# A change to a kernel

A Trainium2 kernel in raw Bass. Each change is traced through the code before it is run; then its result is given, and at the end why.

## The inputs

From the reference program:

~~~python
D_MODEL = 1024
BATCH = 1
SEQ = 512
DEPTH = 2
A_HEADS = 4
A_DK = 64
A_DV = 64
B_HEADS = 8
B_GROUPS = 2
B_HPG = B_HEADS // B_GROUPS
B_DH = 64
C_HEADS = 4
C_DH = 64
MIX_WIDTH = A_HEADS * A_DV + B_HEADS * B_DH + C_HEADS * C_DH
D_FF = 4 * D_MODEL
ROPE_THETA = 500000.0
ROT_DIM = B_DH // 4
EPS = 1e-6
NEG_BIG = -1e30
POS_BIG = 1e30
TINY = 1e-30
HGRN_CHUNK = 64
CMP_BLOCK = 32
CMP_STRIDE = 16
CMP_HIDDEN = 128
SEL_BLOCK = 64
SEL_TOPK = 16
WINDOW = 512
NSA_QBLOCK = 64
FOX_QBLOCK = 128
IN_SPLIT = (
    A_HEADS * A_DK, A_HEADS * A_DK, A_HEADS * A_DV, A_HEADS * A_DV,
    B_HEADS * B_DH,
    B_GROUPS * B_DH, B_GROUPS * B_DH,
    B_GROUPS * B_DH, B_GROUPS * B_DH,
    B_GROUPS * B_DH, B_GROUPS * B_DH,
    3 * B_HEADS,
    C_HEADS * C_DH, C_HEADS * C_DH, C_HEADS * C_DH, C_HEADS,
)
IN_WIDTH = sum(IN_SPLIT)
GRID_W = 64
Q_BLOCK = 128
A_HEAD_DIM = 64
A_ROT = A_HEAD_DIM // 4
A_Q = A_HEADS * 2 * A_HEAD_DIM
A_K = A_HEADS * 2 * A_HEAD_DIM
B_NOPE = 64
def setup_inputs(seed=0):
    out = dict(first_inputs(seed))
    for name, value in second_inputs(seed + 1).items():
        if name != "x":
            out[name + "_2"] = value
    return out
def setup_inputs(seed=0):
    import zlib
    import numpy as np
    out = dict(_drawn_inputs(seed))
    spreads = {}
    factors = {'hgrn_lb_logits': 2.873,
     'hgrn_onorm_g': 4.092,
     'nsa_qn_g': 8.0,
     'nsa_kn_g': 8.0,
     'nsa_cmp_pos': 5.445,
     'fox_qn_g': 5.579,
     'fox_kn_g': 6.067,
     'fox_fb': 27.41,
     'even_lam_q1_2': 7.242,
     'even_lam_k1_2': 8.0,
     'even_lam_q2_2': 8.0,
     'even_lam_k2_2': 6.391,
     'even_subln_g_2': 33.202,
     'even_q_norm_g_2': 8.0,
     'even_w_uq_2': 2.927,
     'even_kv_norm_g_2': 8.0,
     'odd_rel_bias_2': 43.86,
     'b_router_group_2': 6.918,
     'b_router_expert_2': 20.98}
    for name, (base, spread) in spreads.items():
        noise = np.random.default_rng([zlib.crc32(name.encode()), seed]).standard_normal(out[name].shape)
        drawn = base * np.exp(spread * noise) if base else spread * noise
        out[name] = jnp.asarray(drawn.astype(out[name].dtype))
    for name, factor in factors.items():
        out[name] = (out[name] * factor).astype(out[name].dtype)
    return out
~~~

## The kernel

This version passes the check below. Parts that the changes do not touch are left out, as marked.

~~~python
import math
from contextlib import ExitStack
import concourse.bass as bass
from concourse import mybir
F32 = mybir.dt.float32
F32R = mybir.dt.float32r
U32 = mybir.dt.uint32
ALU = mybir.AluOpType
ACT = mybir.ActivationFunctionType
AX = mybir.AxisListType
ADD, SUB, MUL, MAX, MIN = ALU.add, ALU.subtract, ALU.mult, ALU.max, ALU.min
NEG = -1e30
TINY = 1e-30
S, D = 512, 1024
# ... lines 15 to 19 left out
ALPHA = 4 ** 0.25
# ... lines 21 to 26 left out
NCONST = _o
# ... lines 28 to 58 left out
    tok = 2 * (128 * np.arange(4)[None, :, None] + p[:, None, None]) + np.arange(2)[None, None, :]
# ... lines 60 to 87 left out
    reciprocal = tensor_copy = memset = bn_stats = bn_aggr = max = max_index = tensor_single_scalar = _none
# ... lines 89 to 91 left out
        self.S, self.real, self.e, self.seen = S, real, Null(), {}
# ... lines 93 to 95 left out
    def wait_ge(self, name, *key):
        sig = self.S[name]
        if self.counting:
            return
        value = sig.at[key]
        if self.seen.get(name, 0) < value:
            self.seen[name] = value
            self.real.wait_ge(sig.h, value)
# ... lines 104 to 110 left out
    def then(self, name, inst, *key):
        key = key or ("step", self.S[name].n)
        inst.then_inc(*self.S[name](*key))
        self.wait_ge(name, *key)
# ... lines 115 to 121 left out
def bc(ap, axis, n):
    a = ap.unsqueeze(axis)
    sh = list(a.shape)
    sh[axis] = n
    return a.broadcast_to(sh)
# ... lines 127 to 131 left out
def mm(e, out, pairs, start=True, stop=True, skip=False):
# ... lines 133 to 136 left out
class Kern:
    def __init__(self, nc, ctx, A, out, scr):
        self.nc, self.A, self.out, self.xd, self.yd, self.tab = nc, A, out, scr["xd"], scr["yd"], scr["tab"]
        self.total = 52900
# ... lines 141 to 145 left out
        self.bank = [ctx.enter_context(nc.psum_tensor(f"ps{i}", [128, 512], F32)) for i in range(8)]
        self.osem = {n: ctx.enter_context(nc.semaphore("over_" + n)) for n in
                     ("idx", "w", "row", "gath", "turn", "xt", "up", "sig", "v", "down", "y", "out")}
        self.S = Sigs(nc, ctx)
        self.pe, self.dve, self.act = Eng(self.S, nc.tensor), Eng(self.S, nc.vector), Eng(self.S, nc.scalar)
        self.pool, self.sp = Eng(self.S, nc.gpsimd), Eng(self.S, nc.sync)
        self.top = self.pieces = 0
        self.layout()
    def m(self, off, n, parts=128, p0=0):
# ... lines 155 to 161 stand in the diff
        return self.rounded[off, n][:, :]
    def halves(self, off):
        return [self.r(off + 2048 * i, 2048).rearrange("p (k n) -> p k n", k=4) for i in range(2)]
    def block(self, off):
        hs = self.halves(off)
        return lambda kk: hs[kk // 4][:, kk % 4, :]
# ... lines 168 to 172 left out
    def layout(self):
        self.X = self.m(self.alloc(4096), 4096).rearrange("p (t n) -> p t n", t=4)
        self.HTo = self.alloc(4096)
        self.HT = self.m(self.HTo, 4096).rearrange("p (k n) -> p k n", k=8)
        self.slots = [self.alloc(4096) for _ in range(3)]
        self.spare = self.alloc(4096)
# ... lines 179 to 182 left out
        self.ident = const("ident")
# ... lines 184 to 196 left out
        A = self.A
        pairs = [(self.m(co, NCONST), A["c_main"])]
# ... lines 199 to 224 left out
        self.chunks, self.where, self.before, self.freed = weight_chunks(self.A), {}, {}, {}
# ... lines 226 to 252 left out
        sp = self.sp
# ... lines 254 to 273 left out
def dram_chunk(src, k, cols, parts=128):
    c0, n = cols
# ... lines 276 to 331 left out
        self.K, self.S, self.name, self.prev = K, K.S, name, prev.name if prev else None
# ... lines 333 to 348 left out
        K = self.K
# ... lines 350 to 358 left out
        K, S = self.K, self.S
# ... lines 360 to 369 left out
        K = self.K
# ... lines 371 to 376 left out
        K, S = self.K, self.S
# ... lines 378 to 398 left out
class Turn(Stage):
    def __init__(self, K, name, prev, lo, src=None, gain=None, scratch=0):
        self.lo, self.src, self.gain, self.scratch = lo, src, gain, scratch
        super().__init__(K, name, prev)
    def setup(self):
        K = self.K
# ... lines 405 to 416 left out
        K, S = self.K, self.S
# ... lines 418 to 432 left out
        K, S = self.K, self.S
# ... lines 434 to 453 left out
        def high(u):
            act.wait_ge("nx_gain", self.name, u)
            act.e.activation(self.place(self.hr, u), self.gained(u), ACT.Copy).then_inc(*S["nx_hi"](self.name, u))
# ... lines 457 to 462 left out
    def dve(self, dve):
        K, S = self.K, self.S
# ... lines 465 to 481 left out
        v.reciprocal(self.ss, self.ss).then_inc(*S["nx_norm"](self.name, "rec"))
# ... lines 483 to 489 left out
        def low(u):
            dve.wait_ge("nx_hi", self.name, u)
            v.tensor_tensor(self.place(self.lr, u), self.gained(u), self.place(self.hr, u).bitcast(F32),
                            SUB).then_inc(*S["nx_lo"](self.name, u))
# ... lines 494 to 498 left out
class Job:
    def __init__(self, mode, n, chunk, hi, lo, group, first=True, last=True, acts=None, dves=None):
        self.mode, self.n, self.chunk, self.hi, self.lo = mode, n, chunk, hi, lo
        self.group, self.first, self.last, self.acts, self.dves = group, first, last, acts, dves
class Dense(Stage):
    DEPTH = 4
    BANKS = ("dn_ev_a", "dn_ev_v")
    def __init__(self, K, name, prev, jobs, entered=None):
        self.jobs, self.entered = jobs, entered or (prev.name if prev else None)
        super().__init__(K, name, prev)
    def setup(self):
        K = self.K
# ... lines 511 to 513 left out
        for i, (job, kk) in enumerate(self.plan):
            if kk == 7:
                K.frees(job.chunk, "dn_lo", self.p0 + i)
    def piece(self, i):
        K = self.K
        job, kk = self.plan[i]
# ... lines 520 to 522 left out
    def acc(self, job, j):
        return self.K.bank[4 * (job.group % 2) + j]
    def pe(self, pe):
        S = self.S
        pe.wait_end(self.entered)
        for i, (job, kk) in enumerate(self.plan):
            pe.wait_ge("dn_lo", self.p0 + i)
            if kk == 0 and job.first and job.group >= 2:
                for j in range(4):
                    pe.wait_any(self.BANKS, self.name, job.group - 2, j)
            _, wh, wl = self.piece(i)
            self.ready(pe, job, kk)
            xh, xl = job.hi(kk), job.lo(kk)
# ... lines 536 to 542 stand in the diff
            r.then_inc(*S["dn_mm"](self.p0 + i))
            self.pe_beside(pe, i)
    def act(self, act):
        for i in range(3):
            self.high(act, i)
        act.wait_end(self.entered)
        for i, (job, kk) in enumerate(self.plan):
# ... lines 550 to 556 left out
    def high(self, act, i):
        job, kk = self.plan[i]
        w, wh, _ = self.piece(i)
        self.K.wait_weights(act, job.chunk)
        if self.p0 + i >= 4:
            act.wait_ge("dn_mm", self.p0 + i - 4)
        act.e.activation(wh, w, ACT.Copy).then_inc(*self.S["dn_hi"](self.p0 + i))
# ... lines 564 to 567 left out
        for i, (job, kk) in enumerate(self.plan):
# ... lines 569 to 575 left out
    def low(self, dve, i):
        w, wh, wl = self.piece(i)
        dve.wait_ge("dn_hi", self.p0 + i)
        dve.e.tensor_tensor(wl, w, wh.bitcast(F32), SUB).then_inc(*self.S["dn_lo"](self.p0 + i))
# ... lines 580 to 588 left out
        K = self.K
        K.load_weights(K.names.index(self.jobs[-1].chunk))
def copies(dst, view=lambda ps: ps):
    def acts(act, st, job, j, ps):
        if j % 2 == 0:
            act.e.activation(dst(j), view(ps), ACT.Copy).then_inc(*st.S["dn_ev_a"](st.name, job.group, j))
# ... lines 595 to 598 left out
def adds(K, n, alpha=None):
    def dves(dve, st, job, j, ps):
        x = K.X[:, j, 512 * n:512 * n + 512]
        if alpha is None:
            r = dve.e.tensor_tensor(x, x, ps, ADD)
        else:
            r = dve.e.scalar_tensor_tensor(x, x, alpha, ps, MUL, ADD)
        r.then_inc(*st.S["dn_ev_v"](st.name, job.group, j))
    return {"dves": dves}
def head_norm(K, act, dve, name, key, x, n, d, gain, sq, ss):
    S, e = K.S, (act or dve).e
# ... lines 610 to 636 left out
        base = K.L0
        self.l = l
        self.PJ = K.m(base, 4 * 2588).rearrange("p (t n) -> p t n", t=4)
        self.MIXo = base + 4 * 2588
        self.MIX = K.m(self.MIXo, 4096).rearrange("p (t n) -> p t n", t=4)
# ... lines 642 to 647 left out
        self.F = F
        hi, lo = K.block(K.HTo), K.block(F.MIXo)
        jobs = []
        for g, c0 in enumerate(PROJ):
# ... lines 652 to 661 left out
        F, S = self.F, self.S
# ... lines 663 to 670 left out
        F, K, v, jj = self.F, self.K, dve.e, j - 2
# ... lines 672 to 687 left out
        K, F = self.K, self.F
# ... lines 689 to 693 left out
        for g, c0 in enumerate(PROJ):
# ... lines 695 to 707 left out
        K, units, going = self.K, self.units(), []
# ... lines 709 to 733 left out
        self.K, self.F, self.S, self.sid = K, F, K.S, ("np", F.l)
# ... lines 735 to 745 left out
        self.hr = K.m(H0 + 1104, 256).rearrange("p (g i n) -> p g i n", g=2, i=4)
# ... lines 747 to 753 left out
        K, S, l = self.K, self.S, self.F.l
# ... lines 755 to 760 left out
        K, F, S, l = self.K, self.F, self.S, self.F.l
# ... lines 762 to 820 left out
        K, F, S, l = self.K, self.F, self.S, self.F.l
# ... lines 822 to 847 left out
        K, F, S, l, v = self.K, self.F, self.S, self.F.l, dve.e
# ... lines 849 to 913 left out
        self.F, self.N = F, N
        super().__init__(K, name, prev)
    def setup(self):
        K, F = self.K, self.F
        M, W = F.MIXo, F.W
        self.pairs = ((F.T1, F.Kt), tuple(K.m(M + 1024 * i, 1024).rearrange("p (j n) -> p j n", j=2) for i in range(2)))
# ... lines 920 to 927 left out
        K, F, S, sid = self.K, self.F, self.S, self.name
# ... lines 929 to 976 left out
        F, S, sid = self.F, self.S, self.name
# ... lines 978 to 995 left out
        K = self.K
# ... lines 997 to 1000 left out
        F, S, sid, v = self.F, self.S, self.name, dve.e
# ... lines 1002 to 1018 left out
        K, F, S, sid, v = self.K, self.F, self.S, self.name, dve.e
# ... lines 1020 to 1066 left out
class Unit:
    def __init__(self, q, k, nk, mask, v, dv, group, col, first, last, ready=None):
        self.q, self.k, self.nk, self.mask, self.v, self.dv = q, k, nk, mask, v, dv
        self.group, self.col, self.first, self.last, self.ready = group, col, first, last, ready
class Attention(Stage):
    SB, TB, OB = (0, 1, 2), (3, 4), (5, 6, 7)
    def rings(self, off):
        K = self.K
        self.Sb, self.Eb, self.Tb, self.Mb = (
            [K.m(off + 512 * i, 512) for i in r] for r in (range(3), range(3, 7), range(7, 10), range(10, 12)))
    SIZE = 12 * 512
# ... lines 1078 to 1082 left out
    def out(self, g):
        return self.K.bank[self.OB[g % len(self.OB)]]
# ... lines 1085 to 1088 left out
    def dve_first(self, dve):
        pass
    def bias(self, dve, u):
        return self.units[u].mask
    def finish(self, dve, g):
        pass
    def pe_step(self, pe, u):
        pass
    def act_step(self, act, u):
        pass
    def pe(self, pe):
        K, S, sid = self.K, self.S, self.name
# ... lines 1101 to 1124 left out
    def act(self, act):
        K, S, sid = self.K, self.S, self.name
        act.wait_end(self.prev)
        self.act_first(act)
        for ph, u in lagged(len(self.units), 0, 2):
            w = self.units[u]
            if ph == 0:
# ... lines 1132 to 1136 left out
                act.e.activation(self.Eb[u % 4][:, 0:w.nk], src[:, 0:w.nk], ACT.Exp, bias=self.negm(u),
                                 scale=-1.0 if w.mask is not None else 1.0,
# ... lines 1139 to 1145 left out
    def dve(self, dve):
        K, S, sid, v = self.K, self.S, self.name, dve.e
        dve.wait_end(self.prev)
        self.dve_first(dve)
        for ph, u in lagged(len(self.units), 0, 2, 6):
            w = self.units[u]
            if ph == 0:
                s = K.bank[self.SB[u % 3]][:, 0:w.nk]
                if w.mask is not None:
                    m = self.bias(dve, u)
                    dve.wait_ge("at_qk", sid, u)
# ... lines 1157 to 1160 left out
                else:
                    dve.wait_ge("at_qk", sid, u)
                    r = v.tensor_reduce(self.negm(u), s, AX.X, MAX, negate=True)
                r.then_inc(*S["at_max"](sid, u))
# ... lines 1165 to 1175 left out
class Pair:
    def __init__(self, terms, nk, mask, v, group, col, end):
        self.terms, self.nk, self.mask, self.v, self.group, self.col, self.end = terms, nk, mask, v, group, col, end
def three(qh, ql, kh, kl):
    return (qh, kh), (ql, kh), (qh, kl)
class Pairs(Stage):
    RINGS = 14 * 512
    def rings(self, off, scores=0, turned=4, exps=8):
        K = self.K
# ... lines 1185 to 1194 left out
    def turn_bank(self, h):
        return self.K.bank[4 + h]
    def out(self, g):
        return self.K.bank[6 + g % 2]
    def pe_first(self, pe):
        pass
    def act_first(self, act):
# ... lines 1202 to 1207 stand in the diff
        return self.pairs[p].mask[h]
    def weight(self, dve, p):
        r = self.sums(p)
        dve.then("pa_w", dve.e.reciprocal(r, r))
    def pe(self, pe):
        K, S, sid = self.K, self.S, self.name
        pe.wait_end(self.prev)
        self.pe_first(pe)
        opened = set()
# ... lines 1217 to 1222 stand in the diff
                for i in range(3):
                    for h in range(2):
                        q, k = w.terms[h][i]
                        r = pe.e.matmul(self.score_bank(p, h)[:, 0:w.nk], q, k, start=i == 0, stop=i == 2)
                        if i == 2:
                            r.then_inc(*S["pa_qk"](sid, p, h))
# ... lines 1229 to 1240 stand in the diff
                        pe.wait_ge("pa_lo", sid, w.group - 2)
                    first = not self.pe_group(pe, w.group)
                    opened.add(w.group)
                else:
                    first = False
                pe.wait_ge("pa_ea", sid, p)
                pe.wait_ge("pa_ev", sid, p)
# ... lines 1248 to 1254 left out
    def act(self, act):
        K, S, sid = self.K, self.S, self.name
        act.wait_end(self.prev)
        self.act_first(act)
        for ph, p in lagged(len(self.pairs), 0, 2, 4):
            w = self.pairs[p]
            if ph == 0:
                for h in range(2):
                    act.wait_ge("pa_max", sid, p, h)
                    if p >= 3:
                        act.wait_ge("pa_turn", sid, p - 3, h)
                    act.e.activation(self.Eb[p % 3][h][:, 0:w.nk], self.Sb[p % 2][h][:, 0:w.nk], ACT.Exp,
                                     bias=self.negm(p, h), scale=-1.0,
                                     accum_out=self.sums(p, h)).then_inc(*S["pa_exp"](sid, p, h))
            elif ph == 1:
                act.wait_ge("pa_turn", sid, p, 0)
                if p >= 2:
# ... lines 1272 to 1277 stand in the diff
    def dve(self, dve):
        K, S, sid, v = self.K, self.S, self.name, dve.e
        dve.wait_end(self.prev)
        self.dve_first(dve)
        for ph, p in lagged(len(self.pairs), 0, 1, 2, 4):
            w = self.pairs[p]
            if ph == 0:
                for h in range(2):
# ... lines 1286 to 1289 left out
                    v.tensor_tensor_reduce(self.Sb[p % 2][h][:, 0:w.nk], self.score_bank(p, h)[:, 0:w.nk],
                                           m[:, 0:w.nk], -1.0, 3e38, ADD, MIN,
                                           self.negm(p, h)).then_inc(*S["pa_max"](sid, p, h))
# ... lines 1293 to 1298 left out
            elif ph == 2:
                dve.wait_ge("pa_turn", sid, p, 1)
                if p >= 2:
# ... lines 1302 to 1311 stand in the diff
        super().__init__(K, name, prev)
    def setup(self):
        K, F, N = self.K, self.F, self.N
        self.rings(F.W)
        self.SUM = K.m(K.HTo + 3072 + 256, 128)
# ... lines 1317 to 1319 left out
        self.hr, self.lr = K.halves(K.HTo), K.halves(F.MIXo)
        self.pairs = []
        for i in range(4):
            for t in range(4):
                for kind in range(2):
                    nk, c = 128 * (t + 1), slice(128 * t, 128 * t + 128)
                    terms = []
                    for g in range(2):
                        rows = slice(64 * g, 64 * g + 64)
                        terms.append(three(N.QH[rows, i, c], N.QL[rows, i, c], N.KH[rows, kind, 0:nk],
                                           N.KL[rows, kind, 0:nk]))
                    mask = K.cmask[:, 384 - 128 * t:512]
                    vc = (1408, 1664)[kind]
                    self.pairs.append(Pair(terms, nk, (mask, mask),
                                           lambda g, j, vc=vc: F.PJ[:, j, vc + 64 * g:vc + 64 * g + 64], i, 128 * t,
                                           t == 3 and kind == 1))
# ... lines 1336 to 1342 stand in the diff
        K, S, sid, N = self.K, self.S, self.name, self.N
        for t in range(4):
            for h in range(4):
                for gg in range(2):
                    rows, c = slice(64 * gg, 64 * gg + 64), slice(128 * t, 128 * t + 128)
# ... lines 1348 to 1363 left out
    def pe_group(self, pe, i):
        rows = slice(32 * i, 32 * i + 32)
# ... lines 1366 to 1371 left out
    def act_first(self, act):
        K, S, sid = self.K, self.S, self.name
        for b in range(2):
            act.wait_ge("ac_p", sid, "hgrn", b)
            act.e.activation(self.hr[0][:, b, :], K.bank[6 + b][:, :], ACT.Copy).then_inc(*S["ac_a"](sid, "hgrn", b))
        act.wait_ge("ac_v", sid, "sub")
        act.e.activation(self.ce()[:, :, :, 0:31], self.ce()[:, :, :, 0:31], ACT.Exp).then_inc(*S["ac_a"](sid, "exp"))
        for gg in range(2):
            act.wait_ge("ac_p", sid, "turn", gg)
            act.e.activation(self.PT[:, gg], K.bank[2 + gg][:, :].rearrange("p (t n) -> p t n", t=4),
                             ACT.Copy).then_inc(*S["ac_a"](sid, "turn", gg))
    def dve_first(self, dve):
        K, S, sid, v, mx = self.K, self.S, self.name, dve.e, self.mx
        c = self.ce()[:, :, :, 0:31]
        dve.then("ac_v", v.memset(self.CE, 0.0))
        dve.wait_ge("ac_p", sid, "qk")
        for gg in range(2):
            ps = K.bank[gg][:, :].rearrange("p (t h n) -> p t h n", t=4, h=4)
            for t in range(4):
                r = v.tensor_tensor(c[:, t, 4 * gg:4 * gg + 4, :], ps[:, t, :, 0:31], bc(K.cmadd[:, t, 0:31], 1, 4), ADD)
        dve.then("ac_v", r)
        dve.then("ac_v", v.tensor_reduce(mx, c, AX.X, MAX))
        v.tensor_tensor(c, c, bc(mx, 3, 31), SUB).then_inc(*S["ac_v"](sid, "sub"))
        for b in range(2):
            dve.wait_ge("ac_a", sid, "hgrn", b)
            v.tensor_tensor(self.lr[0][:, b, :], K.bank[6 + b][:, :], self.hr[0][:, b, :].bitcast(F32),
                            SUB).then_inc(*S["ac_v"](sid, "hgrn", b))
        dve.wait_ge("ac_a", sid, "exp")
        for t in range(4):
            r = v.tensor_tensor(c[:, t], c[:, t], bc(K.cmmul[:, t, 0:31], 1, 8), MUL)
        dve.then("ac_v", r)
        dve.then("ac_v", v.tensor_reduce(mx, c, AX.X, ADD))
        dve.then("ac_v", v.tensor_scalar(mx, mx, TINY, None, MAX))
        dve.then("ac_v", v.reciprocal(mx, mx))
        dve.then("ac_v", v.tensor_tensor(mx, mx, self.N.gs[:, :, 0:8], MUL))
        v.tensor_tensor(c, c, bc(mx, 3, 31), MUL).then_inc(*S["ac_v"](sid, "p"))
# ... lines 1408 to 1412 left out
class Fox(Pairs):
    def __init__(self, K, name, prev, F):
        self.F = F
        super().__init__(K, name, prev)
    def setup(self):
        K, F = self.K, self.F
# ... lines 1419 to 1426 left out
        self.SUM = K.m(z0 + 48, 32)
        self.Mb = [K.m(K.L0 + 2588 * (1 + i) + 512, 512) for i in range(2)]
        self.hr, self.lr = K.halves(K.HTo), K.halves(F.MIXo)
        self.pairs = []
        for hp in range(2):
            for t in range(4):
                nk, c = 128 * (t + 1), slice(128 * t, 128 * t + 128)
                rows = [slice(64 * h, 64 * h + 64) for h in range(2)]
                terms = [three(self.QH[r, hp, c], self.QL[r, hp, c], self.KH[r, hp, 0:nk], self.KL[r, hp, 0:nk])
                         for r in rows]
                vc = 2328 + 128 * hp
                self.pairs.append(Pair(terms, nk, None, lambda h, j, vc=vc: F.PJ[:, j, vc + 64 * h:vc + 64 * h + 64],
                                       hp, 128 * t, t == 3))
# ... lines 1440 to 1446 stand in the diff
        for t in range(4):
            for i in range(4):
                r = pe.e.transpose(K.bank[t][:, 128 * i:128 * i + 128], F.PJ[:, t, 1816 + 128 * i:1944 + 128 * i], K.ident)
# ... lines 1450 to 1465 left out
        pe.wait_ge("fx_v", sid, "kl", 3)
        pe.wait_ge("fx_v", sid, "cq")
        pe.wait_ge("fx_a", sid, "nc", 3)
    def act_first(self, act):
        K, S, sid = self.K, self.S, self.name
# ... lines 1471 to 1474 left out
        for t in range(4):
            act.wait_ge("fx_p", sid, "turn", t)
            ps, c = K.bank[t][:, :].rearrange("p (i n) -> p i n", i=4), slice(128 * t, 128 * t + 128)
            act.e.activation(self.QH[:, :, c], ps[:, 0:2, :], ACT.Copy, scale=0.125).then_inc(*S["fx_a"](sid, "q", t))
            act.e.activation(self.KH[:, :, c], ps[:, 2:4, :], ACT.Copy).then_inc(*S["fx_a"](sid, "k", t))
        for h in range(4):
            act.wait_ge("fx_p", sid, "nc", h)
            act.e.activation(self.NC[:, h, :], K.bank[5 + h % 2][:, :], ACT.Copy, scale=-1.0).then_inc(*S["fx_a"](sid, "nc", h))
    def dve_first(self, dve):
        K, F, S, sid, v = self.K, self.F, self.S, self.name, dve.e
        z, lf = self.z, self.lf
        dve.then("fx_v", v.tensor_tensor(z.rearrange("p (t h) -> p t h", t=4), F.PJ[:, :, 2584:2588],
                                         bc(K.g[F.l]["fb"], 1, 4), ADD))
        dve.then("fx_v", v.tensor_scalar(lf, z, -1.0, None, MUL))
        v.tensor_tensor(lf, lf, z, MIN).then_inc(*S["fx_v"](sid, "min"))
        dve.wait_ge("fx_a", sid, "exp")
        v.tensor_scalar(lf, lf, 1.0, None, ADD).then_inc(*S["fx_v"](sid, "one"))
        dve.then("fx_v", v.tensor_scalar(z, z, 0.0, None, MIN))
        dve.wait_ge("fx_a", sid, "ln")
        dve.then("fx_v", v.tensor_tensor(lf, z, lf, SUB), sid, "lf")
        lv = lf.rearrange("p (t h) -> p t h", t=4)
        for h in range(4):
            if h >= 2:
                dve.wait_ge("fx_p", sid, "nc", h - 2)
            v.tensor_copy(self.wide[h % 2].rearrange("p (t n) -> p t n", t=4),
                          bc(lv[:, :, h], 2, 128)).then_inc(*S["fx_v"](sid, "wide", h))
        for t in range(4):
            ps, c = K.bank[t][:, :].rearrange("p (i n) -> p i n", i=4), slice(128 * t, 128 * t + 128)
            dve.wait_ge("fx_a", sid, "k", t)
            v.scalar_tensor_tensor(self.QL[:, :, c], ps[:, 0:2, :], 0.125, self.QH[:, :, c].bitcast(F32), MUL,
                                   SUB).then_inc(*S["fx_v"](sid, "ql", t))
            v.tensor_tensor(self.KL[:, :, c], ps[:, 2:4, :], self.KH[:, :, c].bitcast(F32),
                            SUB).then_inc(*S["fx_v"](sid, "kl", t))
        dve.wait_ge("fx_p", sid, "cq")
        dve.then("fx_v", v.tensor_copy(self.cq, K.bank[4][:, 0:16]), sid, "cq")
        dve.wait_ge("fx_a", sid, "nc", 3)
    def bias(self, dve, p, i):
        (hp, t), nk = divmod(p, 4), self.pairs[p].nk
        m, h = self.Mb[i], 2 * hp + i
        if p:
            dve.wait_ge("pa_max", self.name, p - 1, i)
        dve.then("fx_m", dve.e.scalar_tensor_tensor(m[:, 0:nk], self.NC[:, h, 0:nk], self.cq[:, 4 * t + h:4 * t + h + 1],
                                                    self.K.cmask[:, 384 - 128 * t:512], ADD, ADD), self.name, p, i)
        return m
class Ffn(Dense):
    def __init__(self, K, name, prev, l, hlo):
        self.l = l
        base = K.L0
# ... lines 1523 to 1525 left out
        hi, lo = K.block(K.HTo), K.block(hlo)
        jobs, g = [], 0
# ... lines 1528 to 1542 left out
        S, i = self.S, 16 * job.half + 4 * job.c + j
# ... lines 1544 to 1553 left out
    def relu_v(self, dve, st, job, j, ps):
        S, i, v = self.S, 16 * job.half + 4 * job.c + j, dve.e
# ... lines 1556 to 1560 left out
        for i in range(i - 3, i + 1):
            dve.wait_ge("ff_hi", self.name, i)
            v.tensor_tensor(self.al[i % 16], self.R2[i % 4], self.ah[i % 16].bitcast(F32),
                            SUB).then_inc(*S["ff_lo"](self.name, i))
# ... lines 1565 to 1567 left out
class Norm(Stage):
    def __init__(self, K, name, prev, gains):
        self.gains = gains
        super().__init__(K, name, prev)
    def act(self, act):
        K, S, sid = self.K, self.S, self.name
# ... lines 1574 to 1577 left out
        for t in range(4):
            act.e.activation(K.X[:, t, :], K.X[:, t, :], ACT.Identity, bias=nb[:, t:t + 1],
                             scale=self.stats()[1][:, t, 1:2]).then_inc(*S["ln_a"](sid, t))
    def stats(self):
        K = self.K
        return (K.small[:, 64:112].rearrange("p (t k n) -> p t k n", t=4, k=2),
                K.small[:, 112:120].rearrange("p (t n) -> p t n", t=4))
    def dve(self, dve):
        K, S, sid, v = self.K, self.S, self.name, dve.e
# ... lines 1587 to 1602 left out
        dve.wait_ge("d_ln", self.gains.names)
# ... lines 1604 to 1611 left out
        self.K, self.l, self.names = K, l, (names, l)
        self.gb, self.bb = K.m(off, 1024), K.m(off + 1024, 1024)
    def load(self, sp):
        for b, n in ((self.gb, "_g_2"), (self.bb, "_b_2")):
            sp.e.dma_start(b, self.K.A[self.names[0] + n][self.l].partition_broadcast(128)).then_inc(
                *self.K.S["d_ln"](self.names))
# ... lines 1618 to 1624 stand in the diff
            sp.wait_end(self.prev)
            self.loads.load(sp)
        super().sp(sp)
class Even:
    def __init__(self, K):
        o, H = K.L0, K.HTo
        self.QKV = K.m(o, 6144).rearrange("p (t n) -> p t n", t=4)
        self.LC = K.m(o + 6144, 1664).rearrange("p (t n) -> p t n", t=4)
        self.lo = o + 7808
        self.MIX = K.m(o + 7808, 4096).rearrange("p (t n) -> p t n", t=4)
        self.ro = o + 11904
        w0 = self.ro + Attention.SIZE
# ... lines 1637 to 1644 left out
        self.SUM = K.m(H + 1416, 64)
# ... lines 1646 to 1656 left out
class Diff(Attention):
# ... lines 1658 to 1670 left out
    def maps(self, u, m):
        t, h = divmod(u, 4)
        rows = slice(64 * m, 64 * m + 64)
# ... lines 1674 to 1699 left out
    def dve_first(self, dve):
        K, M, S, v = self.K, self.M, self.S, dve.e
        lam_init = 0.8 - 0.6 * math.exp(-0.3 * 0)
        pv = M.lam4.rearrange("p (a b) n -> p a b n", a=2)
        dve.wait_ge("d_even", "even")
        dve.then("df_v", v.tensor_tensor(pv[:, :, 0, :], pv[:, :, 0, :], pv[:, :, 1, :], MUL))
        v.tensor_reduce(M.lam[:, 0:2], pv[:, :, 0, :], AX.X, ADD).then_inc(*S["df_v"]("dots"))
        for t in range(4):
            rope(dve, "df_v", M.QKV[:, t, 0:1024].rearrange("p (n d) -> p n d", n=16), 16, 8, K.rope[:, t, :], M.sc,
                 "rope", t)
        dve.wait_ge("df_lam", "exp")
        dve.then("df_v", v.tensor_tensor(M.lam[:, 2:3], M.lam[:, 1:2], M.lam[:, 0:1], SUB))
        dve.then("df_v", v.tensor_scalar(M.lam[:, 2:3], M.lam[:, 2:3], -lam_init, None, ADD))
        dve.then("df_v", v.tensor_scalar(M.sg, M.sg, 1.0 - lam_init, None, MUL))
# ... lines 1714 to 1873 left out
class Mla(Attention):
# ... lines 1875 to 1877 left out
    def setup(self):
# ... lines 1879 to 1882 left out
        for t in range(4):
            for i in range(4):
                c0 = 128 * (4 * hg + i) + 64
                self.units.append(Unit(M.QT2[:, i, 128 * t:128 * t + 128], M.KT2[:, i, :], 512, None,
                                       lambda j, c0=c0: M.UKV[:, j, c0:c0 + 64], 64, t, 64 * i, i == 0, i == 3))
    def pe_first(self, pe):
        K, M, S, sid, hg = self.K, self.M, self.S, self.name, self.hg
        for t in range(4):
            pe.wait_ge("ml_v", sid, "kf", t)
            for q in range(2):
                if t >= 2:
                    pe.wait_ge("ml_a", sid, t - 2, q)
                for i in range(4):
                    src = M.UQ[:, t, 384 * hg + 96 * i:384 * hg + 96 * i + 96] if q == 0 else M.kf[:, 96 * i:96 * i + 96]
# ... lines 1897 to 1899 left out
    def act_first(self, act):
        K, M, S, sid = self.K, self.M, self.S, self.name
        for t in range(4):
            for q in range(2):
                act.wait_ge("ml_p", sid, t, q)
                act.e.activation((M.QT2, M.KT2)[q][:, :, 128 * t:128 * t + 128],
                                 K.bank[2 * (t % 2) + q][0:96, :].rearrange("p (i n) -> p i n", i=4), ACT.Copy,
                                 scale=(96.0 ** -0.5, 1.0)[q]).then_inc(*S["ml_a"](sid, t, q))
    def dve_first(self, dve):
        M, S, sid, hg, v = self.M, self.S, self.name, self.hg, dve.e
        kv = M.kf.rearrange("p (h d) -> p h d", h=4)
        for t in range(4):
            uk = M.UKV[:, t, 512 * hg:512 * hg + 512].rearrange("p (h d) -> p h d", h=4)
            if t:
                dve.wait_ge("ml_p", sid, t - 1, 1)
            v.tensor_copy(kv[:, :, 0:64], uk[:, :, 0:64]).then_inc(*S["ml_v"](sid, "kn", t))
            v.tensor_copy(kv[:, :, 64:96], bc(M.LC[:, t, 384:416], 1, 4)).then_inc(*S["ml_v"](sid, "kf", t))
    def finish(self, dve, t):
        v, c0 = dve.e, 512 + 256 * self.hg
        r = self.SUM[:, 4 * t:4 * t + 4]
        dve.then("at_f", v.reciprocal(r, r))
# ... lines 1921 to 1995 stand in the diff
        super().__init__(K, name, prev)
    def setup(self):
# ... lines 1998 to 2243 left out
    def act_turned(self, act, e):
        for half in range(2):
            act.wait_ge("ex_turn", self.l, e, half)
            act.e.activation(self.XH[e % 2][:, 4 * half:4 * half + 4, :], self.turned(half),
                             ACT.Copy).then_inc(*self.S["ex_xh"](self.l, e, half))
# ... lines 2249 to 2287 left out
    def dve_turned(self, dve, e):
        for half in range(2):
            k = slice(4 * half, 4 * half + 4)
            dve.wait_ge("ex_xh", self.l, e, half)
            dve.e.tensor_tensor(self.XL[e % 2][:, k, :], self.turned(half), self.XH[e % 2][:, k, :].bitcast(F32),
                                SUB).then_inc(*self.S["ex_xl"](self.l, e, half))
# ... lines 2294 to 2413 left out
class Combine(Stage):
# ... lines 2415 to 2425 left out
    def act(self, act):
        K, l = self.K, self.l
        for t in range(4):
            act.e.activation(K.X[:, t, :], K.X[:, t, :], ACT.Copy, scale=ALPHA).then_inc(*self.S["cb_a"](l, t))
# ... lines 2430 to 2444 left out
def stages(K):
    todo = []
    def add(cls, name, *args, **kw):
        todo.append(cls(K, name, todo[-1] if todo else None, *args, **kw))
        return todo[-1]
    base = K.L0
    add(Setup, "setup")
    for l in range(2):
        F = First(K, l)
        add(Turn, f"norm1_{l}", F.MIXo, gain=K.g[l]["g1"], scratch=F.W)
        add(Proj, f"proj_{l}", F)
        N = NsaPrep(K, F)
# ... lines 2457 to 2463 stand in the diff
    for l in range(2):
        if l == 0:
            M = Even(K)
            add(Turn, "even_x", M.lo, src=lambda t: K.X[:, t, :])
            hi, lo = K.block(K.HTo), K.block(M.lo)
            add(Dense, "even_proj", [
                Job("tok", 512 if c < 3 else 416, ("even", c), hi, lo, c,
                    **copies(lambda j, c=c: M.QKV[:, j, 512 * c:512 * c + 512] if c < 3 else M.LC[:, j, :]))
                for c in range(4)])
            add(Diff, "diff", M)
# ... lines 2474 to 2480 stand in the diff
            qkv = K.m(base, 12288).rearrange("p (t n) -> p t n", t=4)
# ... lines 2482 to 2492 stand in the diff
        E = add(Experts, f"experts_{l}", l, R)
        add(Overflow, f"overflow_{l}", l, R, E)
        gains = Gains(K, l, "ln2", base + 8192)
        add(Combine, f"combine_{l}", l, R, gains)
# ... lines 2497 to 2513 left out
def kernel(**inputs):
# ... lines 2515 to 2525 left out
    for c in range(64):
        c0 = min(max(c - 8, 0), 48)
# ... lines 2528 to 2530 left out
    for n, a in data.items():
        arrays[f"in_{n}"] = a
        A[n] = nc.dram_tensor(f"in_{n}", a.shape, mybir.dt.from_np(a.dtype), kind="ExternalInput").ap()
# ... lines 2534 to 2540 left out
~~~

## The check

Each version is built for the chip and then run in the instruction-level simulator with its race detector on. The run must end, and the outputs must be finite and agree with the reference within bounds. A version can fail by a data race, a semaphore race, a deadlock, NaN or inf, wrong values, a read of memory that it has not written, or a refusal by the build. The simulator fills memory that was never written with NaN and refuses most reads of bytes that still belong to an earlier tile.

## Change 1, to the kernel above

~~~diff
--- before.py
+++ after.py
@@ -155,7 +155,7 @@
         assert off + n <= self.total, (off, n)
         return self.mem[p0:p0 + parts, off:off + n]
     def r(self, off, n):
-        assert off + n <= self.total and n <= 4096, (off, n)
+        assert off + n <= self.total, (off, n)
         if (off, n) not in self.rounded:
             self.rounded[off, n] = self.nc.alloc_sbuf_tensor_at(f"r{off}_{n}", [128, n], F32R,
                                                                 offset=self.at + 4 * off)
@@ -536,7 +536,8 @@
             for j in range(4):
                 c = slice(128 * j, 128 * j + 128)
                 if job.mode == "tok":
-                    o, pairs = self.acc(job, j)[:, 0:job.n], ((xh[:, c], wh), (xh[:, c], wl), (xl[:, c], wh))
+                    rest = xl(j) if callable(xl) else xl[:, c]
+                    o, pairs = self.acc(job, j)[:, 0:job.n], ((xh[:, c], wh), (xh[:, c], wl), (rest, wh))
                 else:
                     o, pairs = self.acc(job, j)[:, :], ((wh[:, c], xh), (wh[:, c], xl), (wl[:, c], xh))
                 r = mm(pe.e, o, pairs, job.first and kk == 0, job.last and kk == 7)
@@ -1202,6 +1203,17 @@
         pass
     def dve_first(self, dve):
         pass
+    def pe_scores_ready(self, pe, p):
+        pass
+    def pe_turn_bank_free(self, pe, p, h):
+        if p:
+            pe.wait_ge("pa_ev" if h else "pa_ea", self.name, p - 1)
+    def pe_turned(self, pe, p):
+        pass
+    def act_turned(self, act, p):
+        pass
+    def dve_turned(self, dve, p):
+        pass
     def pe_group(self, pe, g):
         return False
     def bias(self, dve, p, h):
@@ -1217,6 +1229,7 @@
         for ph, p in lagged(len(self.pairs), 0, 2, 3):
             w = self.pairs[p]
             if ph == 0:
+                self.pe_scores_ready(pe, p)
                 for h in range(2):
                     if p >= 2:
                         pe.wait_ge("pa_max", sid, p - 2, h)
@@ -1229,12 +1242,12 @@
             elif ph == 1:
                 for h in range(2):
                     pe.wait_ge("pa_norm", sid, p, h)
-                    if p:
-                        pe.wait_ge("pa_ev" if h else "pa_ea", sid, p - 1)
+                    self.pe_turn_bank_free(pe, p, h)
                     for j in range(w.nk // 128):
                         c = slice(128 * j, 128 * j + 128)
                         r = pe.e.transpose(self.turn_bank(h)[:, c], self.Eb[p % 3][h][:, c], K.ident)
                     r.then_inc(*S["pa_turn"](sid, p, h))
+                self.pe_turned(pe, p)
             else:
                 if w.group not in opened:
                     if w.group >= 2:
@@ -1272,6 +1285,7 @@
                     act.wait_ge("pa_pv", sid, p - 2)
                 act.e.activation(self.Tb[p % 2][0][:, 0:w.nk], self.turn_bank(0)[:, 0:w.nk],
                                  ACT.Copy).then_inc(*S["pa_ea"](sid, p))
+                self.act_turned(act, p)
             elif w.end:
                 act.wait_ge("pa_pv", sid, p)
                 act.e.activation(self.high(w.group), self.out(w.group)[:, :], ACT.Copy).then_inc(*S["pa_hi"](sid, w.group))
@@ -1302,10 +1316,12 @@
                     dve.wait_ge("pa_pv", sid, p - 2)
                 v.tensor_copy(self.Tb[p % 2][1][:, 0:w.nk],
                               self.turn_bank(1)[:, 0:w.nk]).then_inc(*S["pa_ev"](sid, p))
+                self.dve_turned(dve, p)
             elif w.end:
                 dve.wait_ge("pa_hi", sid, w.group)
-                v.tensor_tensor(self.low(w.group), self.out(w.group)[:, :], self.high(w.group).bitcast(F32),
-                                SUB).then_inc(*S["pa_lo"](sid, w.group))
+                blocks = [a.rearrange("p (t n) -> p t n", t=4)
+                          for a in (self.out(w.group)[:, :], self.high(w.group).bitcast(F32))]
+                v.tensor_tensor(self.low(w.group), *blocks, SUB).then_inc(*S["pa_lo"](sid, w.group))
 class Nsa(Pairs):
     def __init__(self, K, name, prev, F, N, H):
         self.F, self.N, self.H = F, N, H
@@ -1336,7 +1352,7 @@
     def high(self, g):
         return self.hr[(2 + g) // 4][:, (2 + g) % 4, :]
     def low(self, g):
-        return self.lr[(2 + g) // 4][:, (2 + g) % 4, :]
+        return self.lr[(2 + g) // 4][:, (2 + g) % 4, :].rearrange("p (t n) -> p t n", t=4)
     def ce(self):
         return self.CE.rearrange("p (t h n) -> p t h n", t=4, h=8)
     def pe_first(self, pe):
@@ -1440,7 +1456,7 @@
     def high(self, g):
         return self.hr[1][:, 2 + g, :]
     def low(self, g):
-        return self.lr[1][:, 2 + g, :]
+        return self.lr[1][:, 2 + g, :].rearrange("p (t n) -> p t n", t=4)
     def pe_first(self, pe):
         K, F, S, sid = self.K, self.F, self.S, self.name
         lv = self.lf.rearrange("p (t h) -> p t h", t=4)
@@ -1618,7 +1634,7 @@
 class Out(Dense):
     def __init__(self, K, name, prev, chunk, lo, alpha=None, gains=None):
         self.loads = gains
-        jobs = [Job("tok", 512, (*chunk, n), K.block(K.HTo), K.block(lo), n, **adds(K, n, alpha)) for n in range(2)]
+        jobs = [Job("tok", 512, (*chunk, n), K.block(K.HTo), lo, n, **adds(K, n, alpha)) for n in range(2)]
         super().__init__(K, name, prev, jobs)
     def sp(self, sp):
         if self.loads:
@@ -1921,75 +1937,98 @@
         dve.then("at_fin", v.tensor_tensor(self.M.MIX[:, t, c0:c0 + 256].rearrange("p (h d) -> p h d", h=4),
                                            self.out(t)[:, 0:256].rearrange("p (h d) -> p h d", h=4), bc(r, 2, 64), MUL),
                  self.name, t)
-class Odd(Attention):
+class Odd(Pairs):
     def setup(self):
         K = self.K
         o = K.L0
         self.QKV = K.m(o, 12288).rearrange("p (t n) -> p t n", t=4)
         self.rings(o + 12288)
-        w0 = o + 12288 + self.SIZE
-        self.TBs = [K.m(w0 + 896 * i, 896) for i in range(2)]
-        self.QK = [K.m(K.HTo + 1024 * i, 1024) for i in range(3)]
-        self.SUM = K.m(K.HTo + 3072, 128)
-        self.units = []
-        for h in range(16):
-            hp, hh = divmod(h, 2)
-            rows, qb = slice(64 * hh, 64 * hh + 64), self.QK[hp % 3]
+        w0 = o + 12288 + self.RINGS
+        self.tables = [K.m(w0 + 896 * i, 896) for i in range(4)]
+        self.SUM = K.m(w0 + 3584, 128)
+        self.QK = [[K.r(K.spare + 2048 * i + 512 * j, 512) for j in range(4)] for i in range(2)]
+        self.hr = K.halves(K.HTo)
+        self.rest = [K.r(o + 3072 * t, 1024) for t in range(4)]
+        whole = K.r(o, 12288).rearrange("p (t n) -> p t n", t=4)
+        self.lows = [whole[:, :, 128 * g:128 * g + 128] for g in range(8)]
+        self.pairs = []
+        for hp in range(8):
+            qh, ql, kh, kl = self.QK[hp % 2]
             for t in range(4):
-                s0 = 64 * (6 - 2 * t)
-                self.units.append(Unit(qb[rows, 128 * t:128 * t + 128], qb[rows, 512:1024], 512,
-                                       self.TBs[h % 2][:, s0:s0 + 512],
-                                       lambda j, h=h: self.QKV[:, j, 2048 + 64 * h:2112 + 64 * h], 64, h, 64 * t,
-                                       t == 0, t == 3))
-    OB = (5, 6)
+                c, s0 = slice(128 * t, 128 * t + 128), 64 * (6 - 2 * t)
+                rows = [slice(64 * h, 64 * h + 64) for h in range(2)]
+                self.pairs.append(Pair([three(qh[r, c], ql[r, c], kh[r, :], kl[r, :]) for r in rows], 512,
+                                       [self.table(hp, h)[:, s0:s0 + 512] for h in range(2)],
+                                       lambda h, j, c0=2048 + 128 * hp: self.QKV[:, j, c0 + 64 * h:c0 + 64 * h + 64],
+                                       hp, 128 * t, t == 3))
+    def table(self, hp, h):
+        return self.tables[2 * (hp % 2) + h]
+    def high(self, g):
+        return self.hr[g // 4][:, g % 4, :]
+    def low(self, g):
+        return self.lows[g]
+    def lo(self, kk):
+        return lambda j: self.rest[j][:, 128 * kk:128 * kk + 128]
     def sp(self, sp):
         rel = self.K.A["rel"]
         sp.wait_end(self.prev)
         for h in range(16):
-            if h >= 2:
-                sp.wait_ge("at_max", self.name, 4 * (h - 2) + 3)
-            tb, s = self.TBs[h % 2], self.S[f"d_rel{h % 2}"]
+            hp, i = divmod(h, 2)
+            if hp >= 2:
+                sp.wait_ge("pa_max", self.name, 4 * (hp - 2) + 3, i)
+            tb, s = self.table(hp, i), self.S[f"d_rel{h % 4}"]
             sp.e.dma_start(tb[0:64, :], rel[h, :, 1:15, :].rearrange("c j n -> c (j n)")).then_inc(*s(h))
             sp.e.dma_start(tb[64:128, :], rel[h, :, 0:14, :].rearrange("c j n -> c (j n)")).then_inc(*s(h))
-    def turn_heads(self, pe, k):
-        K, S, sid, (hp, q) = self.K, self.S, self.name, divmod(k, 2)
-        if k >= 1:
-            pe.wait_ge("od_a", sid, k - 1)
-        for t in range(4):
-            c = 1024 * q + 128 * hp
-            r = pe.e.transpose(K.bank[7][:, 128 * t:128 * t + 128], self.QKV[:, t, c:c + 128], K.ident)
-        r.then_inc(*S["od_p"](sid, k))
-    def evacuate_heads(self, act, k):
-        K, S, sid, (hp, q) = self.K, self.S, self.name, divmod(k, 2)
-        if hp >= 3:
-            act.wait_ge("at_qk", sid, 8 * (hp - 3) + 7)
-        act.wait_ge("od_p", sid, k)
-        act.e.activation(self.QK[hp % 3][:, 512 * q:512 * q + 512], K.bank[7][:, :], ACT.Copy,
-                         scale=(0.125, 1.0)[q]).then_inc(*S["od_a"](sid, k))
+    def pe_heads(self, pe, hp):
+        K, S, sid = self.K, self.S, self.name
+        for q in range(2):
+            if hp:
+                pe.wait_ge("od_v", sid, hp - 1, q)
+            for t in range(4):
+                c = 1024 * q + 128 * hp
+                r = pe.e.transpose(self.turn_bank(q)[:, 128 * t:128 * t + 128], self.QKV[:, t, c:c + 128], K.ident)
+            r.then_inc(*S["od_p"](sid, hp, q))
+    def act_heads(self, act, hp):
+        for q in range(2):
+            act.wait_ge("od_p", self.name, hp, q)
+            act.e.activation(self.QK[hp % 2][2 * q], self.turn_bank(q)[:, :], ACT.Copy,
+                             scale=(0.125, 1.0)[q]).then_inc(*self.S["od_a"](self.name, hp, q))
+    def dve_heads(self, dve, hp):
+        for q in range(2):
+            dve.wait_ge("od_a", self.name, hp, q)
+            hi, lo = self.QK[hp % 2][2 * q:2 * q + 2]
+            dve.e.scalar_tensor_tensor(lo, self.turn_bank(q)[:, :], (0.125, 1.0)[q], hi.bitcast(F32), MUL,
+                                       SUB).then_inc(*self.S["od_v"](self.name, hp, q))
     def pe_first(self, pe):
-        self.turn_heads(pe, 0)
-        self.turn_heads(pe, 1)
+        self.pe_heads(pe, 0)
+        self.pe_heads(pe, 1)
     def act_first(self, act):
-        self.evacuate_heads(act, 0)
-        self.evacuate_heads(act, 1)
-    def pe_step(self, pe, u):
-        if u % 8 == 0:
-            pe.wait_ge("od_a", self.name, u // 4 + 1)
-        if u % 4 == 0 and u < 56:
-            self.turn_heads(pe, u // 4 + 2)
-    def act_step(self, act, u):
-        if u % 4 == 2 and u < 56:
-            self.evacuate_heads(act, u // 4 + 2)
-    def bias(self, dve, u):
-        dve.wait_ge(f"d_rel{u // 4 % 2}", u // 4)
-        return self.units[u].mask
-    def finish(self, dve, h):
-        v = dve.e
-        r = self.SUM[:, 4 * h:4 * h + 4]
-        dve.then("at_f", v.reciprocal(r, r))
-        dve.then("at_fin", v.tensor_tensor(self.QKV[:, :, 64 * h:64 * h + 64],
-                                           self.out(h)[:, 0:256].rearrange("p (t d) -> p t d", t=4), bc(r, 2, 64), MUL),
-                 self.name, h)
+        self.act_heads(act, 0)
+        self.act_heads(act, 1)
+    def dve_first(self, dve):
+        self.dve_heads(dve, 0)
+        self.dve_heads(dve, 1)
+    def pe_scores_ready(self, pe, p):
+        if p % 4 == 0:
+            pe.wait_ge("od_v", self.name, p // 4, 1)
+    def pe_turn_bank_free(self, pe, p, h):
+        super().pe_turn_bank_free(pe, p, h)
+        pe.wait_ge("od_v", self.name, max(1, min(7, p // 4 + 1)), h)
+    def pe_turned(self, pe, p):
+        if p % 4 == 3 and p < 24:
+            pe.wait_ge("pa_ea", self.name, p)
+            pe.wait_ge("pa_ev", self.name, p)
+            self.pe_heads(pe, p // 4 + 2)
+    def act_turned(self, act, p):
+        if p % 4 == 3 and p < 24:
+            self.act_heads(act, p // 4 + 2)
+    def dve_turned(self, dve, p):
+        if p % 4 == 3 and p < 24:
+            self.dve_heads(dve, p // 4 + 2)
+    def bias(self, dve, p, i):
+        h = 2 * (p // 4) + i
+        dve.wait_ge(f"d_rel{h % 4}", h)
+        return self.pairs[p].mask[i]
 class Router(Stage):
     def __init__(self, K, name, prev, l, ln):
         self.l, self.ln = l, ln.name
@@ -2457,7 +2496,7 @@
         H = add(Hgrn, f"hgrn_{l}", F, N)
         add(Nsa, f"nsa_{l}", F, N, H)
         add(Fox, f"fox_{l}", F)
-        add(Out, f"out_{l}", ("o", l), F.MIXo)
+        add(Out, f"out_{l}", ("o", l), K.block(F.MIXo))
         hlo = base + 16384
         add(Turn, f"norm2_{l}", hlo, gain=K.g[l]["g2"], scratch=hlo + 4096)
         add(Ffn, f"ffn_{l}", l, hlo)
@@ -2474,7 +2513,8 @@
             add(MlaProj, "mla_proj", M)
             for hg in range(2):
                 add(Mla, f"mla_{hg}", M, hg)
-            mixed, lo, chunk = lambda t: M.MIX[:, t, :], base, ("even_o",)
+            add(Turn, "mix2_0", base, src=lambda t: M.MIX[:, t, :])
+            lo_of, chunk = K.block(base), ("even_o",)
         else:
             lo = base + 12288
             add(Turn, "odd_x", lo, src=lambda t: K.X[:, t, :])
@@ -2482,11 +2522,9 @@
             add(Dense, "odd_proj", [
                 Job("tok", 512, ("odd", c), K.block(K.HTo), K.block(lo), c,
                     **copies(lambda j, c=c: qkv[:, j, 512 * c:512 * c + 512])) for c in range(6)])
-            add(Odd, "odd")
-            mixed, chunk = lambda t: qkv[:, t, 0:1024], ("odd_o",)
+            lo_of, chunk = add(Odd, "odd").lo, ("odd_o",)
         gains = Gains(K, l, "ln1", base + 22300)
-        add(Turn, f"mix2_{l}", lo, src=mixed)
-        add(Out, f"out2_{l}", chunk, lo, alpha=ALPHA, gains=gains)
+        add(Out, f"out2_{l}", chunk, lo_of, alpha=ALPHA, gains=gains)
         ln = add(Norm, f"ln1_{l}", gains)
         add(Turn, f"route_x_{l}", None, src=lambda t: K.X[:, t, :])
         R = add(Router, f"router_{l}", l, ln)
~~~

### Trace

1. Diff in order.
   - `r`: the `n <= 4096` assert goes; the space assert stays.
   - `Dense.pe`: the third operand may be `xl(j)`.
   - `Pairs`: five hooks; the old `if p:` wait moves into `pe_turn_bank_free`; `low` is written as [128,4,128].
   - `Nsa.low` and `Fox.low` get the same view.
   - `Out` takes a `lo` function instead of an offset.
   - `Odd` becomes a `Pairs` stage: split Q/K in `K.spare`, four tables, semaphores `d_rel0..3`, `od_p`, `od_a`, `od_v`, high halves in `HTo`, low halves over the Q columns of `QKV`.
   - Stage list: `mix2_1` goes, and `out2_1` follows `odd` directly.

2. Space. With o = `K.L0`: QKV ends at 12288, rings add 7168 (19456), tables 4*896 (23040), SUM 128 (23168). `Gains` at `base + 22300` already needs 24348, so Odd adds no new maximum. Gains overlap tables and SUM, but `sp.wait_end(self.prev)` precedes `self.loads.load(sp)`, and prev is now `odd`. In spare, the last piece is 2048+1536+512 = 4096, exactly its allocation.

3. Start of Odd. PE `pe_heads(0)` transposes into turn banks 4 and 5 (`4 + h`). ACT copies hi after `od_p(0,q)`; DVE forms lo after `od_a(0,q)`. `pe_heads(1)` waits `od_v(0,q)` per bank, so no two engines hold a bank at once. Is there a cycle? ACT and DVE need only `od_p(0,q)`, issued without a wait. `dve_first` and `act_first` run heads 0 and 1 in the same order. It closes.

4. Middle: p=3. `lagged(...,0,2,3)` puts the PE transpose of p=3 two ticks after its scores. Then `pe_turned` waits `pa_ea(3)` and `pa_ev(3)` before `pe_heads(2)`. ACT issues `pa_ea(3)` before `act_turned`, and DVE issues `pa_ev(3)` before `dve_turned`; their other needs at that point are `pa_turn(3,h)` and `pa_pv(1)`, already issued by PE. ACT then waits `od_p(2,q)`, DVE waits `od_a(2,q)`: one direction only. With phase 0 first, score 5 is already issued before PE stops; with the reverse order, ACT and DVE reach their copies of p=3 before needing score 5. Neither order deadlocks.

5. Next transpose, p=4: `pe_turn_bank_free` waits `pa_ea(3)` or `pa_ev(3)`, and `od_v(2,h)`. For p=0..3 the index is 1, for p=20..23 it is 6, for p=24..31 it is 7. Heads 7 are issued at p=23, the last p with `p % 4 == 3 and p < 24`. Every awaited key is issued earlier in PE order or by `pe_first`. Banks 4 and 5 are therefore free of both ACT and DVE readers.

6. Reuse of QK. Heads k are turned with pair 4k-5, and overwrite `QK[k % 2]`, last read by the scores of pair 4(k-2)+3 = 4k-5, issued two ticks before. The Trainium skill's TensorE page states that matmuls start and end in program order, so `od_p(k,q)` covers those reads. DVE's earlier read of hi is covered by `od_v(k-1,q)`, awaited by PE. Scores of pair 4k wait `od_v(k,1)`; DVE issues q=0 then q=1, and lo depends on hi. Closed.

7. Does spare collide with `Dense` pieces? The piece address is left out, so the worst case is tested. `Out.act` runs `self.high(act, i)` three times before `wait_end`. ACT's last Odd act is `high(7)` after `pa_pv(31)`, behind all score matmuls; DVE's `low` then waits `dn_hi`. On entry, `act.wait_end(self.prev)` stands before `act_first`. No overlap in time appears.

8. Tables. `table(hp,i)` index equals h % 4. For h=4, sp waits `pa_max(3,0)`, the last read of table 0 by pair 3; for h=15 it waits `pa_max(23,1)`. Both DMAs of one h share a semaphore and the key holds the later value, so DVE waits for both. The next user of that semaphore starts only after that wait is proven through `pa_max`. The 16-count rule for DMA in the Trainium skill is not strained: only one h is in flight per semaphore.

9. Pairs data. 32 pairs need 4 floats each, as Fox has 8 pairs in 32: 128 fits. Ring pieces are 14*512. Group g has four pairs, `end` at t=3; `out(g)` is bank 6 or 7, and a third group waits `pa_lo(g-2)`. Terms use partitions 0..63 and 64..127 with [64,128] and [64,512] operands, the Fox form. V columns are 2048+128hp+64h, matching heads 2hp and 2hp+1.

10. Low over Q. Group 0 writes `whole[:, :, 0:128]`, that is o+3072t..+128. Q of head pair 0 was last read by `pe_heads(0)`, long before `pa_pv(3)` and `pa_hi(0)`. For g=7 the columns are 896..1023, read by heads 7 at p=23, before `pa_pv(31)`. K starts at 1024, so no live column is hit. DVE inputs are one PSUM and one SBUF operand, output four-byte; all three shapes are [128,4,128].

11. Reading it. `lo(kk)` gives `self.rest[j][:, 128*kk:...]` at o+3072j+128kk: the same bytes `lows[kk]` wrote for token block j. The write is named through the 12288 tensor and the read through a 1024 tensor. Both are F32R at the same offset, so bytes and dtype agree; whether a builder check goes by tensor name is not shown. PE in `Out` does `pe.wait_end(self.entered)`, with entered = `odd`, so order holds. Layout is channel rows by token columns, which `xh[:, c]` in HTo shares; block g holds heads 2g, 2g+1, the same channel order as before.

12. Other users. `K.block(F.MIXo)` equals the old value; `Nsa.low` and `Fox.low` only split 512 into 4*128. For l=0, `mix2_0` writes at `base` and `K.block(base)` reads it. For l=1 the removed Turn's waits are replaced by the wait on `odd`; the high halves are written in HTo by ACT after odd_proj ended.

13. Weighing. No fault emerged. The riskiest new access is PE's read of `rest` under a second name; it is closed for ordering by `pe.wait_end(self.entered)` and for bytes by the equal addresses. The bank sharing of heads and turned scores is closed by `pe_turn_bank_free` and the waits in `pe_turned`. The forecast is a pass, with residual doubt about a build check on aliased F32R tensors.

Verdict before the run: it passes the check (chance of passing: 80 in 100).

### Result

The version read memory that it had not written, or went out of bounds.

~~~text
RuntimeError: Attempt to read data for sbuf tensor r28088_1024_120 (id: 79) accessed memory that's potentially conflicting with
  - r28088_12288_124 (line 160, 
~~~

## Trying a fix

The message, cut after "(line 160,", refuses a read through `r28088_1024_120`; the conflicting tensor is `r28088_12288_124`. Both begin at `K.L0` = 28088. In `Odd.setup`, `self.rest[0]` makes the 1024-wide tensor and `whole` the 12288-wide one. DVE writes the low halves through `self.lows`, views of `whole`; the PE in `out2_1` reads them through `self.rest`, which nothing writes. Step 11 saw the two names but let equal bytes and dtype settle it; order is indeed held by `pe.wait_end(self.entered)`. The fault is the change's `lo`, with `rest`. A repair must read through the tensor last written. Indexing `self.lows[kk]` by token block does so for all four blocks, without splitting the one DVE write. The high halves and `self.QK` already use one tensor each.

~~~diff
--- before.py
+++ after.py
@@ -1949,5 +1949,4 @@
         self.QK = [[K.r(K.spare + 2048 * i + 512 * j, 512) for j in range(4)] for i in range(2)]
         self.hr = K.halves(K.HTo)
-        self.rest = [K.r(o + 3072 * t, 1024) for t in range(4)]
         whole = K.r(o, 12288).rearrange("p (t n) -> p t n", t=4)
         self.lows = [whole[:, :, 128 * g:128 * g + 128] for g in range(8)]
@@ -1969,5 +1968,5 @@
         return self.lows[g]
     def lo(self, kk):
-        return lambda j: self.rest[j][:, 128 * kk:128 * kk + 128]
+        return lambda j: self.lows[kk][:, j, :]
     def sp(self, sp):
         rel = self.K.A["rel"]
~~~

`self.lows[kk][:, j, :]` begins at 28088 + 3072j + 128kk and has shape [128,128], the same bytes as before, now under the name through which they were written. No wait, count or space total changes, and four tensors disappear. Left over is the risk of a second fault in `Out` or later stages that this refusal hid, or of wrong values from the new low halves. Both look small beside the direct match with the message. Chance of passing: 87 in 100.

The patched version passed the check.

The run confirms that reading through the views by which the low halves were written satisfies the check; the patched version was not run on a chip. Address, shape, type and waits stay as they were, so the program does the same as before and only the check is quieted. The patch adds no order and gives up no part of the change but the `rest` names.

## Why change 1 failed

The check's text, read with the message, decides the case: most reads of a tensor are refused while its bytes still belong to a write through another tensor. `r` keys on `(off, n)` and calls `alloc_sbuf_tensor_at` for each new key, so equal addresses do not make one owner. Before the change, `out2_1` read `K.block(lo)`, which the Turn `mix2_1` prepared, likely through the same cached halves.

On a chip the bytes, the F32R type and the order through `pe.wait_end(self.entered)` are the same either way; only the checker objects, by the code.

The trace in hindsight. Step 11 went wrong. It found the exact place, "The write is named through the 12288 tensor and the read through a 1024 tensor", then closed it with "bytes and dtype agree" and left the matter as a builder check "not shown". Yet the check's text says that the simulator "refuses most reads of bytes that still belong to an earlier tile", and `self.rounded[off, n]` gives each pair its own allocation. Those two printed facts were reason enough to expect a refusal. Step 13 repeated the error by closing the riskiest access "for bytes by the equal addresses" and by placing the doubt in the build instead of the simulator's read check.

Steps 2, 6 and 8 hold on the space, the reuse of `QK` and the one `h` in flight per semaphore, and the patched version passed with all of that unchanged.

To carry over. When a change views one region through two separately allocated tensors at overlapping offsets, check that each read goes through the tensor that wrote the bytes last; equal addresses and a correct wait do not satisfy this simulator's ownership check.
